# A change to a kernel

A Trainium2 kernel in Tile for eight cores. Each change is traced through the code before it is run; then its result is given, and at the end why.

## The inputs

From the reference program:

~~~python
D_MODEL = 1024
BATCH = 1
SEQ = 512
DEPTH = 2
HEAD_DIM = 128
N_MEM_TOK = 256
MEM_HEADS = 4
MEM_W = MEM_HEADS * HEAD_DIM
A_GROUPS = ((128, 1), (512, 4), (2048, 16))
N_A_GROUPS = len(A_GROUPS)
A_HEADS = 8
A_W = A_HEADS * HEAD_DIM
B_Q_HEADS = 8
B_KV_HEADS = 2
B_GROUP = B_Q_HEADS // B_KV_HEADS
B_W = B_Q_HEADS * HEAD_DIM
B_KV_W = B_KV_HEADS * HEAD_DIM
MIX_W = A_W
BRANCH_W = MIX_W + MEM_W
IN_A = 3 * N_A_GROUPS * A_W + MEM_W + BRANCH_W
IN_B = B_W + 2 * B_KV_W + MEM_W + BRANCH_W
ROPE_THETA = 500000.0
ROT_DIM_A = HEAD_DIM // 4
AXIAL_THETA = 10000.0
GRID_W = 64
Q_BLOCK = 128
EPS = 1e-6
N_A = (DEPTH + 1) // 2
N_B = DEPTH // 2
kernel_name = 'hybrid_dilated_axial_gqa_encoder'
_drawn_inputs = setup_float32
def setup_float32(seed: int = 0) -> dict:
    key = jax.random.key(0)
    ks = jax.random.split(key, 16)
    nrm = jax.random.normal
    f32 = jnp.float32
    return {
        'x': nrm(ks[0], (BATCH, SEQ, D_MODEL), f32),
        'mem': nrm(ks[1], (BATCH, N_MEM_TOK, D_MODEL), f32),
        'norm_g': 1.0 + 0.01 * nrm(ks[2], (DEPTH, D_MODEL), f32),
        'mem_norm_g': 1.0 + 0.01 * nrm(ks[3], (DEPTH, D_MODEL), f32),
        'w_mem_kv': nrm(ks[4], (DEPTH, D_MODEL, 2 * MEM_W), f32) * D_MODEL ** -0.5,
        'mem_qn_g': 1.0 + 0.01 * nrm(ks[5], (DEPTH, HEAD_DIM), f32),
        'mem_kn_g': 1.0 + 0.01 * nrm(ks[6], (DEPTH, HEAD_DIM), f32),
        'w_out': nrm(ks[7], (DEPTH, BRANCH_W, D_MODEL), f32) * BRANCH_W ** -0.5,
        'w_in_a': nrm(ks[8], (N_A, D_MODEL, IN_A), f32) * D_MODEL ** -0.5,
        'qn_a': 1.0 + 0.01 * nrm(ks[9], (N_A, N_A_GROUPS, HEAD_DIM), f32),
        'kn_a': 1.0 + 0.01 * nrm(ks[10], (N_A, N_A_GROUPS, HEAD_DIM), f32),
        'w_in_b': nrm(ks[11], (N_B, D_MODEL, IN_B), f32) * D_MODEL ** -0.5,
        'qn_b': 1.0 + 0.01 * nrm(ks[12], (N_B, HEAD_DIM), f32),
        'kn_b': 1.0 + 0.01 * nrm(ks[13], (N_B, HEAD_DIM), f32),
    }
def setup_float32(seed=0):
    import zlib
    import numpy as np
    out = dict(_drawn_inputs(seed))
    spreads = {}
    factors = {'norm_g': 8.0,
     'mem_norm_g': 8.0,
     'mem_qn_g': 8.0,
     'mem_kn_g': 8.0,
     'qn_a': 8.0,
     'kn_a': 8.0,
     'qn_b': 8.0,
     'kn_b': 8.0}
    for name, (base, spread) in spreads.items():
        noise = np.random.default_rng([zlib.crc32(name.encode()), seed]).standard_normal(out[name].shape)
        drawn = base * np.exp(spread * noise) if base else spread * noise
        out[name] = __import__('jax').numpy.asarray(drawn.astype(out[name].dtype))
    for name, factor in factors.items():
        out[name] = (out[name] * factor).astype(out[name].dtype)
    return out
def setup_inputs():
    return {k: jnp.asarray(v).astype(jnp.bfloat16) for k, v in setup_float32(0).items()}
~~~

## The kernel

This version passes the check below. Parts that the changes do not touch are left out, as marked.

~~~python
import numpy as np
import concourse.bass as bass
from concourse import mybir
BF = mybir.dt.bfloat16
F32 = mybir.dt.float32
FR = mybir.dt.float32r
FH = mybir.dt.float16
AF = mybir.ActivationFunctionType
ALU = mybir.AluOpType
AX = mybir.AxisListType
RG = [list(range(8))]
EPS = 1e-6
NEG = -1e30
QS = 128.0 ** -0.5
def input_shard_spec():
    return {}
def _bf16(a):
    import ml_dtypes
    return np.ascontiguousarray(np.asarray(a, np.float32).astype(ml_dtypes.bfloat16))
def _angles(pos, dim, theta):
    inv = theta ** (-np.arange(0, dim, 2, dtype=np.float32) / np.float32(dim))
    return pos.astype(np.float32)[:, None] * inv[None, :].astype(np.float32)
def _tables():
    S = 512
# ... lines 25 to 57 left out
def kernel(tc, ins, outs):
    nc = tc.nc
    PE, ACT, DVE, POOL, SP = nc.tensor, nc.scalar, nc.vector, nc.gpsimd, nc.sync
# ... lines 61 to 65 left out
    with tc.sbuf_pool(name="sb", bufs=1) as sb, tc.psum_pool(name="ps", bufs=1) as pp, tc.manual_schedule():
        def psum(tag, bufs, dt=F32, w=512):
            return pp.tile([128, w], dt, name=tag, tag=tag, bufs=bufs)
        onesh = sb.tile([128, 128], FH, name="onesh")
        zh = sb.tile([128, 512], FH, name="zh")
        DVE.memset(zh[:], 0.0)
        DVE.memset(onesh[:], 1.0)
        spin_ = psum("o", 1)
        def spin(n, w=512, t=None):
            t = spin_ if t is None else t
            for _ in range(n):
                PE.matmul(t[:, 0:w], onesh[:], zh[:, 0:w], start=True, stop=True, skip_group_check=True)
# ... lines 78 to 81 left out
        xt = sb.tile([128, 4, 1024], BF, name="xt", tag="xt")
        cbf = sb.tile([128, 768], BF, name="cbf")
        gv1 = sb.tile([16, 128], BF, name="gv1")
        gva = sb.tile([6, 128], BF, name="gva")
        gvb = sb.tile([22, 128], BF, name="gvb")
        c32 = sb.tile([128, 280], F32, name="c32")
        cbfm = sb.tile([128, 516], BF, name="cbfm")
        memt = sb.tile([128, 2, 1024], BF, name="memt")
        rb = sb.tile([128, 256], F32, name="rb")
        xo = sb.tile([128, 512], BF, name="xo")
        ACT.dma_start(out=cbf[:, 0:256], in_=cbfd[:, 0:256])
        ACT.dma_start(out=gv1[:], in_=ins["norm_g"].rearrange("l (j p) -> (l j) p", p=128))
        POOL.dma_start(out=gva[0:3, :], in_=ins["qn_a"][0])
        POOL.dma_start(out=gva[3:6, :], in_=ins["kn_a"][0])
# ... lines 96 to 105 left out
        def load_pair(src3, c0, c1):
            st_ = sb.tile([128, 2, 8, 128], BF, name="stg", tag="stg", bufs=3)
            SP.dma_start(out=st_[:, 0], in_=src3[:, :, bass.ds(c0, 128)])
            SP.dma_start(out=st_[:, 1], in_=src3[:, :, bass.ds(c1, 128)])
            return st_
        def cast(dst, st_, engs=(POOL, POOL)):
            for u in range(2):
                (engs[u].copy if engs[u] is ACT else engs[u].tensor_copy)(dst[:, :, u * 128:u * 128 + 128], st_[:, u])
        def load_wb(name, lo, hi, **kw):
            t = sb.tile([128, 2, 4, hi - lo], BF, name=name, **kw)
            for h in range(2):
                SP.dma_start(out=t[:, h], in_=wbd[:, h, :, lo:hi])
            return t
        wqk_ = sb.tile([128, 3, 8, 256], FR, name="wqk", tag="big")
        wqk = [wqk_[:, g] for g in range(3)]
        wv_ = sb.tile([128, 3, 8, 256], FR, name="wv3", tag="big2")
        wvg, wv23 = wv_[:, 0], wv_[:, 1]
        wmm = sb.tile([128, 8, 256], FR, name="wmm")
        wkv1 = sb.tile([128, 2, 8, 128], BF, name="wkv1")
        hm = (pid_s // 2) * 128
        own = pid_s * 128
        SP.dma_start(out=xt[:, 0, :], in_=x[0, 0:128, :])
        st0 = load_pair(wa, own, own + 3072)
        SP.dma_start(out=xt[:, 1, :], in_=x[0, 128:256, :])
        SP.dma_start(out=c32[:], in_=c32d[:, :])
# ... lines 131 to 137 left out
        kvg16 = sb.tile([128, 8, 256], FH, name="kvg16")
        yg = sb.tile([128, 8, 64], FH, name="yg")
        ymg = sb.tile([128, 8, 64], FH, name="ymg")
        KT = sb.tile([128, 2, 8, 64], FH, name="KT")
        VB = sb.tile([128, 4, 256], FH, name="VB")
        col = tc.collective(replica_groups=RG, shared_outs=[kvg16[:], yg[:], ymg[:], KT[:], VB[:]], sems=4)
        cc = col.__enter__()
        sem_kv, sem_ym, sem_y, sem_b = cc.sems
        ones32 = sb.tile([128, 2], F32, name="ones32")
        POOL.memset(ones32[:], 1.0)
        c40 = sb.tile([128, 1], F32, name="c40")
        POOL.memset(c40[:], 40.0)
        idh = sb.tile([128, 128], FH, name="idh")
        id32 = sb.tile([128, 128], F32, name="id32")
        pair_ = sb.tile([128, 2, 64], F32, name="pair")
        ident32 = id32[:]
        ng32 = sb.tile([128, 2, 8], F32, name="ng32")
        mg32 = sb.tile([128, 2, 8], F32, name="mg32")
        gg = sb.tile([128, 12], F32, name="gg")
        gbr = sb.tile([128, 448], F32, name="gbr")
        TA = sb.tile([128, 4, 3, 2, 32], F32, name="TA", tag="TA")
        TB = sb.tile([128, 4, 3, 2, 32], F32, name="TB", tag="TB")
# ... lines 160 to 164 left out
        junk = sb.tile([128, 1024], BF, name="junk")
        ss = sb.tile([128, 8], F32, name="ss")
        rr = sb.tile([128, 8], F32, name="rr")
        er = sb.tile([128, 8], F32, name="er")
        lnr = sb.tile([128, 8], F32, name="lnr")
        xgT = sb.tile([128, 8, 512], FR, name="xgT", tag="x16")
        def stats(lo, hi):
            DVE.tensor_scalar(ss[:, lo:hi], ss[:, lo:hi], 1.0 / 1024, EPS, op0=ALU.mult, op1=ALU.add)
            ACT.activation(lnr[:, lo:hi], ss[:, lo:hi], AF.Ln)
            ACT.activation(rr[:, lo:hi], lnr[:, lo:hi], AF.Exp, scale=-0.5)
            DVE.tensor_scalar(er[:, lo:hi], ss[:, lo:hi], EPS, None, op0=ALU.mult)
        def xtile(i):
            for jh in range(2):
                t = psum("S" if i % 2 else "tr", 2, BF, 1024)
                for j in range(4):
                    c = (jh * 4 + j) * 128
                    PE.transpose(t[:, j * 128:(j + 1) * 128], xt[:, i, c:c + 128], ident)
                DVE.tensor_tensor(xgT[:, jh * 4:jh * 4 + 4, i * 128:(i + 1) * 128],
                                  t[:, 0:512].rearrange("p (a b) -> p a b", a=4),
                                  ng32[:, 0, jh * 4:jh * 4 + 4].unsqueeze(2).broadcast_to([128, 4, 128]), op=ALU.mult)
        def xsq(i):
            ACT.activation(junk[:], xt[:, i, :], AF.Square, accum_out=ss[:, i:i + 1])
        qT = [sb.tile([128, 512], FR, name=f"qT{g}", tag=f"qT{g}") for g in range(3)]
        kT = [sb.tile([128, 512], FR, name=f"kT{g}", tag=f"kT{g}") for g in range(3)]
        def rstd(dst, src, eps_ap, sc=1.0 / 128):
            DVE.scalar_tensor_tensor(dst, src, sc, eps_ap, op0=ALU.mult, op1=ALU.add)
            ACT.activation(dst, dst, AF.Ln)
            ACT.activation(dst, dst, AF.Exp, scale=-0.5)
        def qk_half(g, tp, t, ps):
            i = tp * 2 + t
            for j in range(8):
                PE.matmul(ps[:, t * 256:t * 256 + 256], xgT[:, j, i * 128:(i + 1) * 128], wqk[g][:, j, :],
                          start=(j == 0), stop=(j == 7))
        def qk_mm(g, tp):
            ps = psum("pj", 3)
            for t in range(2):
                qk_half(g, tp, t, ps)
            return ps
        def qk_sq(ps):
            sq = sb.tile([128, 4], F32, name="sq", tag="sq", bufs=2)
            for u in range(4):
                ACT.activation(junk[:, 0:128], ps[:, u * 128:u * 128 + 128], AF.Square, accum_out=sq[:, u:u + 1])
            return sq
        def qk_rstd(tp, sq):
            rq = sb.tile([128, 4], F32, name="rq", tag="rq", bufs=2)
            rstd(rq[:].rearrange("p (a b) -> p a b", a=2), sq[:].rearrange("p (a b) -> p a b", a=2),
                 er[:, tp * 2:tp * 2 + 2].unsqueeze(2).broadcast_to([128, 2, 2]))
            return rq
        def qk_rope(g, tp, ps, rq):
            qk = sb.tile([128, 2, 2, 128], F32, name="qk", tag="qk", bufs=3)
            DVE.tensor_tensor(qk[:].rearrange("p a b c -> p (a b) c"), ps[:].rearrange("p (a c) -> p a c", a=4),
                              rq[:].unsqueeze(2).broadcast_to([128, 4, 128]), op=ALU.mult)
            r1 = sb.tile([128, 2, 2, 32], F32, name="r1", tag="r1", bufs=2)
            r2 = sb.tile([128, 2, 2, 32], F32, name="r2", tag="r2", bufs=2)
            DVE.tensor_tensor(r1[:], qk[:, :, :, 0:32], TA[:, tp * 2:tp * 2 + 2, g], op=ALU.mult)
            for hf in range(2):
                DVE.tensor_tensor(r2[:, :, :, 16 * hf:16 * hf + 16], qk[:, :, :, 16 - 16 * hf:32 - 16 * hf],
                                  TB[:, tp * 2:tp * 2 + 2, g, :, 16 * hf:16 * hf + 16], op=ALU.mult)
            DVE.tensor_tensor(qk[:, :, :, 0:32], r1[:], r2[:], op=ALU.add)
            return qk
        def qk_tr(g, tp, qk):
            tq = psum("tr", 2)
            for u in range(2):
                for t in range(2):
                    PE.transpose(tq[:, u * 256 + t * 128:u * 256 + t * 128 + 128], qk[:, t, u, :], ident32)
            return tq
        def qk_out(g, tp, tq):
            DVE.tensor_scalar(kT[g][:, tp * 256:tp * 256 + 256], tq[:, 256:512], gg[:, 3 + g:4 + g], None, op0=ALU.mult)
            ACT.activation(qT[g][:, tp * 256:tp * 256 + 256], tq[:, 0:256], AF.Copy, scale=gg[:, g:g + 1])
# ... lines 234 to 236 left out
        def tables(lo, hi, DVE=DVE):
            n = hi - lo
            DVE.tensor_tensor(TAv[:, :, lo:hi], cA[:, 0].unsqueeze(2).broadcast_to([128, 4, n, 32]), g6[:, lo:hi].unsqueeze(1).broadcast_to([128, 4, n, 32]), op=ALU.mult)
            for hf in range(2):
                DVE.tensor_tensor(TBv[:, :, lo:hi, 16 * hf:16 * hf + 16], cA[:, 1, :, 16 * hf:16 * hf + 16].unsqueeze(2).broadcast_to([128, 4, n, 16]),
                                  g6[:, lo:hi, 16 - 16 * hf:32 - 16 * hf].unsqueeze(1).broadcast_to([128, 4, n, 16]), op=ALU.mult)
# ... lines 243 to 288 left out
        SP.dma_start(out=cbf[:, 256:768], in_=cbfd[:, 256:768])
        SP.dma_start(out=cbfm[:], in_=cbfd[:, 768:1284])
        def step(g, tp, old):
            ps = qk_mm(g, tp)
            tq = qk_tr(*old)
            sq = qk_sq(ps)
            rq = qk_rstd(tp, sq)
            qk_out(old[0], old[1], tq)
            return qk_rope(g, tp, ps, rq)
# ... lines 298 to 300 left out
        dsel = sb.tile([128, 4, 128], F32, name="dsel", tag="dsel")
# ... lines 302 to 304 left out
        xm = sb.tile([128, 8, 256], FR, name="xm", tag="xt")
        rm = sb.tile([128, 2], F32, name="rm")
        em = sb.tile([128, 2], F32, name="em")
# ... lines 308 to 313 left out
        SP.dma_start(out=wkv1[:, 0], in_=wk1[:, :, bass.ds(hm, 128)])
        SP.dma_start(out=wkv1[:, 1], in_=wk1[:, :, bass.ds(hm + 512, 128)])
        rres = sb.tile([128, 4], F32, name="rres")
# ... lines 317 to 325 left out
        wbkv = load_wb("wbkv", 1024, 1536)
        vg = sb.tile([128, 4, 256], FH, name="vg", tag="v1")
        v23 = sb.tile([128, 4, 256], FH, name="v23")
        def v_half(i, ps, u):
            o_ = (i % 2) * 256
            for j in range(8):
                lt = xgT[:, j, i::4] if u else xgT[:, j, i * 128:(i + 1) * 128]
                PE.matmul(ps[:, o_:o_ + 256], lt, (wv23 if u else wvg)[:, j, :], start=(j == 0), stop=(j == 7))
        def va_evac(i, ps, eng):
            if eng is ACT:
                for t in range(2):
                    ACT.activation(vg[:, i + t, :], ps[:, t * 256:t * 256 + 256], AF.Copy, scale=rr[:, i + t:i + t + 1])
            else:
                DVE.tensor_tensor(vg[:, i:i + 2, :], ps[:].rearrange("p (a b) -> p a b", a=2),
                                  rr[:, i:i + 2].unsqueeze(2).broadcast_to([128, 2, 256]), op=ALU.mult)
        def vb_evac(i, ps):
            o_ = (i % 2) * 256
            ACT.activation(v23[:, i, :], ps[:, o_:o_ + 256], AF.Copy, scale=rres[:, i:i + 1])
        def sig_a(g_ap, tmp_tag, shape):
            e = sb.tile(shape, F32, name="sgm_" + tmp_tag, tag={"a": "sga", "m": "sgm"}[tmp_tag])
            DVE.tensor_scalar(e[:], g_ap, -1.0, 40.0, op0=ALU.mult, op1=ALU.min)
            return e
        def sig_b(e):
            ACT.activation(e[:], e[:], AF.Exp)
            ACT.activation(e[:], e[:], AF.Ln, bias=1.0)
            ACT.activation(e[:], e[:], AF.Exp, scale=-1.0)
        nM = sb.tile([128, 4], F32, name="nM")
        nM2 = sb.tile([128, 4, 2], F32, name="nM2")
        D = sb.tile([128, 128, 4], BF, name="D", tag="D")
        def smax(d):
            S1 = psum("S", 2)
            PE.matmul(S1[:], ident, mk1(d), start=True, stop=False)
            PE.matmul(S1[:], qT[0][:, d::4], kT[0][:], start=False, stop=True)
            DVE.tensor_reduce(nM2[:, d, 0:1], S1[:], axis=AX.X, op=ALU.max)
            S2 = psum("S", 2)
            PE.matmul(S2[:, 0:256], ident, cbf[:, 256:512], start=True, stop=False, skip_group_check=True)
            for g in (1, 2):
                PE.matmul(S2[:, (g - 1) * 128:g * 128], qT[g][:, d::4], kT[g][:, d::4], start=False, stop=True, skip_group_check=True)
            DVE.tensor_reduce(nM2[:, d, 1:2], S2[:, 0:256], axis=AX.X, op=ALU.max)
            DVE.tensor_reduce(nM[:, d:d + 1], nM2[:, d, :], axis=AX.X, op=ALU.max, negate=True)
            DVE.tensor_scalar(D[:, :, d], ident, nM[:, d:d + 1], None, op0=ALU.mult)
        gsT = sb.tile([128, 512], FH, name="gsT", tag="gsT")
        gs = sb.tile([128, 4, 128], FH, name="gs", tag="gs")
        mT0 = sb.tile([128, 8, 256], FR, name="mT0", tag="mT")
        mT1 = sb.tile([128, 8, 128], FH, name="mT1")
        k0 = sb.tile([128, 256], FR, name="k0")
        v0 = sb.tile([128, 2, 128], FH, name="v0")
        kv16 = sb.tile([128, 2, 128], FH, name="kv16")
        mraw = sb.tile([128, 2, 8, 128], BF, name="mraw", tag="PT")
        def mem_tr(i):
            for jh in range(2):
                t = psum("S", 2, BF, 1024)
                for j in range(4):
                    c = (jh * 4 + j) * 128
                    PE.transpose(t[:, j * 128:(j + 1) * 128], memt[:, i, c:c + 128], ident)
                ACT.copy(mraw[:, i, jh * 4:jh * 4 + 4, :], t[:, 0:512].rearrange("p (a b) -> p a b", a=4))
        def mem_gain(i):
            for l in ((1, 0) if i == 0 else (0,)):
                d_ = mT1[:] if l else mT0[:, :, i * 128:i * 128 + 128]
                POOL.tensor_tensor(d_, mraw[:, i], mg32[:, l, :].unsqueeze(2).broadcast_to([128, 8, 128]), op=ALU.mult)
        def mkv_mm(l, i, ps):
            for j in range(8):
                if l:
                    for u in range(2):
                        PE.matmul(ps[:, u * 128:u * 128 + 128], mT1[:, j, :], wkv1[:, u, j, :], start=(j == 0 and u == 0), stop=(j == 7), skip_group_check=True)
                else:
                    PE.matmul(ps[:, 0:256], mT0[:, j, i * 128:i * 128 + 128], wv_[:, 2, j, :], start=(j == 0), stop=(j == 7))
        def mkv_evac(l, i, ps):
            sq = sb.tile([128, 4], F32, name="sq", tag="sq", bufs=2)
            ACT.activation(junk[:, 0:128], ps[:, 0:128], AF.Square, accum_out=sq[:, 0:1])
            rq = sb.tile([128, 4], F32, name="rq", tag="rq", bufs=2)
            rstd(rq[:, 0:1], sq[:, 0:1], er[:, 4 + i:5 + i])
            km = sb.tile([128, 128], F32, name="km", tag="km", bufs=2)
            return km, lambda: DVE.tensor_scalar(km[:], ps[:, 0:128], rq[:, 0:1], None, op0=ALU.mult)
        def mkv_v(l, i, ps):
            ACT.activation(kv16[:, 1, :] if l else v0[:, i, :], ps[:, 128:256], AF.Copy, scale=rr[:, 4 + i:5 + i])
        def mkv_tr(l, i, km):
            tq = psum("tr", 2)
            PE.transpose(tq[:, 0:128], km[:], ident32)
            DVE.tensor_scalar(kv16[:, 0, :] if l else k0[:, i * 128:i * 128 + 128], tq[:, 0:128], gg[:, 8 + l:9 + l], None, op0=ALU.mult)
# ... lines 406 to 450 left out
        vb_evac(3, pb)
        pq = psum("pj", 3)
        for t in range(2):
            for j in range(8):
                PE.matmul(pq[:, t * 256:t * 256 + 256], xm[:, j, t * 128:(t + 1) * 128], wmm[:, j, :], start=(j == 0), stop=(j == 7))
        Df = D[:].rearrange("p l d -> p (l d)")
        wo0 = sb.tile([128, 12, 1024], BF, name="wo0", tag="big")
        SP.dma_start(out=wo0[:], in_=ins["w_out"][0].rearrange("(j p) c -> p j c", p=128))
        for h in range(2):
            SP.dma_start(out=rb[64 * h:64 * h + 64, :], in_=rbd[bass.ds(pid_s * 64, 64), :])
            SP.dma_start(out=xo[64 * h:64 * h + 64, :], in_=x[0, bass.ds(pid_s * 64, 64), 512 * h:512 * h + 512])
        wbq = load_wb("wbq", 0, 1024, tag="x16")
        gsm = sb.tile([128, 2, 128], FH, name="gsm")
        gsmT = sb.tile([128, 256], FH, name="gsmT")
        qmT = sb.tile([128, 256], FR, name="qmT")
        PT = sb.tile([128, 4, 512], FH, name="PT", tag="PT")
# ... lines 467 to 484 left out
        def pv_mm(i):
            lo = 64 if i == 0 else 0
            hi = 192 if i == 3 else 256
            q0 = 128 * i - 64
            for dst, a1, a2, a3 in ((dn, onesh[:], onesh[:], onesh[:]), (oT, vg[:, i, 0:128], v23[:, i, 0:128], v23[:, i, 128:256])):
                PE.matmul(dst[:, q0 + lo:q0 + hi], a1, PT[:, i, lo:hi], start=(i == 0), stop=False, skip_group_check=True)
                PE.matmul(dst[:, i::4], a2, PT[:, i, 256:384], start=False, stop=False, skip_group_check=True)
                PE.matmul(dst[:, i::4], a3, PT[:, i, 384:512], start=False, stop=(i == 3), skip_group_check=True)
# ... lines 493 to 495 left out
        sq = sb.tile([128, 4], F32, name="sq", tag="sq", bufs=2)
        for t in range(2):
            ACT.activation(junk[:, 0:128], psv[:, t, 0, :], AF.Square, accum_out=sq[:, t:t + 1])
        rq = sb.tile([128, 4], F32, name="rq", tag="rq", bufs=2)
        rstd(rq[:, 0:2], sq[:, 0:2], em[:])
        qm = sb.tile([128, 2, 128], F32, name="qm", tag="qm")
        DVE.tensor_tensor(qm[:], psv[:, :, 0, :], rq[:, 0:2].unsqueeze(2).broadcast_to([128, 2, 128]), op=ALU.mult)
        grm = sb.tile([128, 2, 128], F32, name="grm", tag="grm")
# ... lines 504 to 523 left out
        S = psum("S", 2)
        for t in range(2):
            PE.matmul(S[:, t * 256:t * 256 + 256], qmT[:, t * 128:(t + 1) * 128], k0[:], start=True, stop=True)
        nMm = sb.tile([128, 2], F32, name="nMm")
        DVE.tensor_reduce(nMm[:], S[:, 0:512].rearrange("p (t k) -> p t k", t=2), axis=AX.X, op=ALU.max, negate=True)
        Dm = sb.tile([128, 2, 128], BF, name="Dm", tag="Dm")
# ... lines 530 to 533 left out
        wbg = sb.tile([128, 2, 4, 1536], BF, name="wbg", tag="big2")
        TAB = sb.tile([128, 2, 2, 128], F32, name="TAB", tag="sga")
# ... lines 536 to 542 left out
        PTm = sb.tile([128, 512], FH, name="PTm", tag="PTm")
# ... lines 544 to 564 left out
        ytm = sb.tile([128, 256], F32, name="ytm", tag="qm")
        rdm = sb.tile([128, 256], F32, name="rdm", tag="grm")
        ym = sb.tile([128, 8, 64], FH, name="ym")
# ... lines 568 to 574 left out
        y = sb.tile([128, 512], FH, name="y")
        yt = sb.tile([128, 512], F32, name="yt", tag="dsel")
        rd = [sb.tile([128, 256], F32, name=f"rd{u}", tag=("gr", "TA")[u]) for u in range(2)]
# ... lines 578 to 582 left out
        for u in range(2):
            DVE.tensor_tensor(y[:, u * 256:u * 256 + 256], yt[:, u * 256:u * 256 + 256], rd[u][:], op=ALU.mult)
        n_y = cc.remote_dma_broadcast_einops(yg[:], y[:].rearrange("p (s t) -> p s t", s=8), remote_sem=sem_y, rearrange="R p S f -> S p R f")
        POOL.memset(wbg[:, 0, 0, 0:2], 0.0)
        SP.dma_start(out=wbg[:, 0], in_=wbd[:, 0, :, 2048:3584])
        pm1 = psum("S", 2)
        mkv_mm(1, 0, pm1)
        sspin = psum("S", 2)
        spin(4, t=sspin)
        km1, f1 = mkv_evac(1, 0, pm1)
        f1()
        mkv_v(1, 0, pm1)
        ACT.dma_start(out=wbg[:, 1], in_=wbd[:, 1, :, 2048:3584])
        spin(2, t=sspin)
        mkv_tr(1, 0, km1)
        cc.wait_inc(sem_ym, n_ym, acquire=[ymg[:]])
        yms = sb.tile([128, 4, 64], FH, name="yms")
        POOL.tensor_copy(yms[:].unsqueeze(2), ymg[:].rearrange("p (m h) t -> p m h t", h=2)[:, :, bass.ds(pid_g // 4, 1), :])
        n_kv = cc.remote_dma_broadcast_einops(kvg16[:], kv16[:].rearrange("p a b -> p (a b)"), remote_sem=sem_kv, repeat="R p f -> S p R f")
        cc.wait_inc(sem_y, n_y, acquire=[yg[:]])
        DVE.tensor_tensor(pair_[:], ident[:, 0:64].unsqueeze(1).broadcast_to([128, 2, 64]), ident[:, 64:128].unsqueeze(1).broadcast_to([128, 2, 64]), op=ALU.add)
        pair = pair_[:].rearrange("p a b -> p (a b)")
        def outproj(acc, ylist, w):
            for n_, k in enumerate([8, 9, 10, 11, 0, 1, 2, 3, 4, 5, 6, 7]):
                for h in range(2):
                    PE.matmul(acc[64 * h:64 * h + 64, :], ylist[k], w[:, k, 512 * h:512 * h + 512],
                              start=(n_ == 0), stop=(n_ == 11), skip_group_check=True)
        acc = psum("pj", 3)
        outproj(acc, [yms[:, k, :] for k in range(0)] + [yg[:, k, :] for k in range(8)] + [yms[:, k, :] for k in range(4)], wo0)
        x1 = sb.tile([128, 512], F32, name="x1")
        x1h = sb.tile([128, 512], FH, name="x1h", tag="gs")
        DVE.tensor_tensor(x1h[:], acc[:], xo[:], op=ALU.add)
        s1 = sb.tile([128, 1], F32, name="s1")
        spin(4, 256)
        th = psum("tr", 2, FH, 1024)
        for jj in range(4):
            PE.transpose(th[:, jj * 128:(jj + 1) * 128], x1h[:, jj * 128:(jj + 1) * 128], idh[:])
        ACT.activation(junk[:, 0:512], x1h[:], AF.Square, accum_out=s1[:])
        hT = sb.tile([128, 2, 4, 64], FH, name="hT")
        DVE.tensor_tensor(hT[:], th[:, 0:512].rearrange("p (j h t) -> p h j t", j=4, h=2),
                          ng32[:, 1, :].rearrange("p (h j) -> p h j", h=2).unsqueeze(3).broadcast_to([128, 2, 4, 64]), op=ALU.mult)
        spin(4, 256)
        tp_ = psum("tr", 2)
        PE.matmul(tp_[:, 0:1], pair, s1[:], start=True, stop=True)
        rs = sb.tile([128, 1], F32, name="rs")
        er1 = sb.tile([128, 1], F32, name="er1")
        DVE.tensor_scalar(rs[:], tp_[:, 0:1], 1.0 / 1024, EPS, op0=ALU.mult, op1=ALU.add)
        DVE.tensor_scalar(er1[:], rs[:], EPS, None, op0=ALU.mult)
        ACT.activation(rs[:], rs[:], AF.Ln)
        ACT.activation(rs[:], rs[:], AF.Exp, scale=-0.5)
        dg = sb.tile([64, 64], FH, name="dg")
        DVE.tensor_scalar(dg[:], ident[0:64, 0:64], rs[0:64, :], None, op0=ALU.mult)
        DVE.tensor_tensor(x1[:], acc[:], xo[:], op=ALU.add)
        def proj2(acc_ap, w, c0, c1, n):
            for k in range(8):
                for hh, c in ((0, c0), (1, c1)):
                    PE.matmul(acc_ap[64 * hh:64 * hh + 64, 0:n], hT[:, k // 4, k % 4, :], w[:, k // 4, k % 4, c:c + n],
                              start=(k == 0), stop=(k == 7), skip_group_check=True)
        def normrope(dst, src, n, p0, qk, rope):
            s = slice(p0, 128)
            sqb = sb.tile([128, 4], F32, name="sq", tag="sq", bufs=2)
            for u in range(n):
                ACT.activation(junk[s, 0:128], src[s, u * 128:u * 128 + 128], AF.Square, accum_out=sqb[s, u:u + 1])
            rqb = sb.tile([128, 4], F32, name="rq", tag="rq", bufs=2)
            def factor():
                DVE.scalar_tensor_tensor(sqb[s, 0:n], sqb[s, 0:n], 1.0 / 128, er1[s, :].broadcast_to([128 - p0, n]), op0=ALU.mult, op1=ALU.add)
                ACT.activation(rqb[s, 0:n], sqb[s, 0:n], AF.Ln)
                ACT.activation(rqb[s, 0:n], rqb[s, 0:n], AF.Exp, scale=-0.5)
            sv = src[s, 0:n * 128].rearrange("p (a c) -> p a c", a=n)
            bc = rqb[s, 0:n].unsqueeze(2).broadcast_to([128 - p0, n, 128])
            if not rope:
                factor()
                return lambda: DVE.tensor_tensor(dst[s], sv, bc, op=ALU.mult)
            ta = sb.tile([128, 4, 128], F32, name="tab", tag="qT1")
            tb = sb.tile([128, 4, 128], F32, name="tbb", tag="qT2")
            factor()
            DVE.tensor_tensor(ta[s, 0:n], sv, TAB[s, 0, qk].unsqueeze(1).broadcast_to([128 - p0, n, 128]), op=ALU.mult)
            for hf in range(2):
                DVE.tensor_tensor(tb[s, 0:n, 64 * hf:64 * hf + 64], sv[:, :, 64 - 64 * hf:128 - 64 * hf],
                                  TAB[s, 1, qk, 64 * hf:64 * hf + 64].unsqueeze(1).broadcast_to([128 - p0, n, 64]), op=ALU.mult)
            DVE.tensor_tensor(ta[s, 0:n], ta[s, 0:n], tb[s, 0:n], op=ALU.add)
            DVE.tensor_tensor(dst[s], ta[s, 0:n], bc, op=ALU.mult)
        kvp = psum("pj", 3)
        proj2(kvp, wbkv, 256, 0, 256)
        rsb = psum("tr", 2)
        PE.matmul(rsb[:, 0:64], onesh[0:64, :], dg[:], start=True, stop=True)
        vb = sb.tile([64, 256], FH, name="vb")
        kb = sb.tile([128, 2, 128], FH, name="kb")
        qp = psum("pj", 3)
        proj2(qp, wbq, 0, 512, 512)
        rsc = sb.tile([128, 64], F32, name="rsc")
        hTn = sb.tile([128, 2, 4, 64], FH, name="hTn")
        normrope(kb, kvp, 2, 64, 1, True)
        ACT.copy(rsc[:], rsb[:, 0:64])
        POOL.tensor_tensor(hTn[:].rearrange("p h j t -> p (h j) t"), hT[:].rearrange("p h j t -> p (h j) t"),
                           rsc[:].unsqueeze(1).broadcast_to([128, 8, 64]), op=ALU.mult)
        ACT.activation(vb[:], kvp[0:64, 0:256], AF.Copy, scale=rs[0:64, :])
        n_b = cc.remote_dma_broadcast_einops(VB[:], vb[:], remote_sem=sem_b, repeat="R (p j) f -> S (R p) j f", sizes={"p": 16, "j": 4})
        tk = psum("tr", 2, FH, 1024)
        for h in range(2):
            PE.transpose(tk[:, h * 64:h * 64 + 64], kb[64:128, h, :], idh[64:128, 64:128])
        kbT = sb.tile([128, 128], FH, name="kbT")
        DVE.tensor_copy(kbT[:], tk[:, 0:128])
        mp = psum("pj", 3)
        proj2(mp, wbm, 0, 256, 256)
        n_b += cc.remote_dma_broadcast_einops(KT[:], kbT[:].rearrange("p (h t) -> p h t", h=2), remote_sem=sem_b, repeat="R p h t -> S p h R t")
        qb = sb.tile([128, 4, 128], FH, name="qb", tag="v1")
        normrope(qb, qp, 4, 0, 0, True)
        wo1 = sb.tile([128, 12, 1024], BF, name="wo1", tag="big")
        ACT.dma_start(out=wo1[:], in_=ins["w_out"][1].rearrange("(j p) c -> p j c", p=128))
        gp1 = psum("S", 2)
        gp2 = psum("S", 2)
        def gates(b0, b1):
            for b in range(b0, b1):
                for k in range(8):
                    PE.matmul((gp1 if b < 8 else gp2)[:, (b % 8) * 64:(b % 8) * 64 + 64], wbg[:, k // 4, k % 4, b * 128:b * 128 + 128], hTn[:, k // 4, k % 4, :],
                              start=(k == 0), stop=(k == 7), skip_group_check=True)
        gates(0, 8)
        qmb = sb.tile([128, 2, 128], FH, name="qmb")
        qm_mul = normrope(qmb, mp, 2, 0, 0, False)
        eB = sb.tile([128, 512], F32, name="eB", tag="TB")
        eBm = sb.tile([128, 256], F32, name="eBm", tag="sgm")
        DVE.tensor_scalar(eB[:], gp1[:], -1.0, 40.0, op0=ALU.mult, op1=ALU.min)
        tk = psum("tr", 2, FH, 1024)
        for u in range(4):
            PE.transpose(tk[:, u * 128:u * 128 + 128], qb[:, u, :], idh[:])
        QT = sb.tile([128, 2, 4, 64], FH, name="QT", tag="gsT")
        DVE.tensor_copy(QT[:], tk[:, 0:512].rearrange("p (u h t) -> p h u t", u=4, h=2))
        QTf = QT[:].rearrange("p h u t -> p h (u t)")
        qm_mul()
        for a_ in (dict(), dict(bias=1.0), dict(scale=-1.0)):
            ACT.activation(eB[:], eB[:], AF.Ln if a_.get("bias") else AF.Exp, **a_)
        tk = psum("tr", 2, FH, 1024)
        for u in range(2):
            PE.transpose(tk[:, u * 128:u * 128 + 128], qmb[:, u, :], idh[:])
        QmT = sb.tile([128, 2, 2, 64], FH, name="QmT")
        ACT.activation(QmT[:], tk[:, 0:256].rearrange("p (u h t) -> p h u t", u=2, h=2), AF.Copy, scale=gg[:, 7:8])
        cc.wait_inc(sem_b, n_b, acquire=[KT[:], VB[:]])
        cc.wait_inc(sem_kv, n_kv, acquire=[kvg16[:]])
        col.__exit__(None, None, None)
        xa = sb.tile([128, 2, 8, 256], BF, name="xa", tag="xt")
        col = tc.collective(replica_groups=RG, shared_outs=[xa[:]], sems=2)
        cc = col.__enter__()
        sem_x = cc.sems
        nMq = [sb.tile([128, 2], F32, name=f"nMq{h}") for h in range(2)]
        Dq = [sb.tile([128, 2, 128], BF, name=f"Dq{h}", tag=("D", "Dq1")[h]) for h in range(2)]
        k1v = kvg16[:].rearrange("p (m s) (a e) -> p m s a e", s=2, a=2)
        for h in range(2):
            for t in range(2):
                Sq = psum("pj", 3)
                PE.matmul(Sq[:], QT[:, h, t * 2:t * 2 + 2, :].rearrange("p a b -> p (a b)"),
                          KT[:, h].rearrange("p r t -> p (r t)"), start=True, stop=True)
                DVE.tensor_reduce(nMq[h][:, t:t + 1], Sq[:], axis=AX.X, op=ALU.max, negate=True)
                if h + t == 1:
                    gates(8 + 2 * h, 10 + 2 * h)
            DVE.tensor_tensor(Dq[h][:], ident.unsqueeze(1).broadcast_to([128, 2, 128]), nMq[h][:].unsqueeze(2).broadcast_to([128, 2, 128]), op=ALU.mult)
        ACT.activation(eBm[:], gp2[:, 0:256], AF.Relu, bias=c40[:, 0:1])
        ACT.activation(eBm[:], eBm[:], AF.Exp, scale=-1.0, bias=c40[:, 0:1])
        ACT.activation(eBm[:], eBm[:], AF.Ln, bias=1.0)
        ACT.activation(eBm[:], eBm[:], AF.Exp, scale=-1.0)
        Sm = [psum("tr", 2) for _ in range(2)]
        nMb = sb.tile([128, 2], F32, name="nMb")
        Db = sb.tile([128, 2, 128], BF, name="Db", tag="Dm")
        gsB = sb.tile([128, 768], FH, name="gsB")
        PB = [sb.tile([128, 4, 256], FH, name=f"PB{h}", tag=f"kT{h}") for h in range(2)]
        PTb = sb.tile([128, 512], FH, name="PTb", tag="PTm")
        def stb(h, jp):
            st = psum("pj", 3)
            PE.matmul(st[:].rearrange("p (a b) -> p a b", a=2), ones, Dq[h][:].rearrange("p t q -> p (t q)").unsqueeze(1).broadcast_to([128, 2, 256]),
                      start=True, stop=False, skip_group_check=True)
            for a in range(2):
                PE.matmul(st[:, a * 256:a * 256 + 256], KT[:, h].rearrange("p r t -> p (r t)")[:, jp * 2 + a::4], QTf[:, h, :], start=False, stop=True, skip_group_check=True)
            ACT.activation(PB[h][:, jp * 2:jp * 2 + 2, :].rearrange("p a b -> p (a b)"), st[:], AF.Exp)
        def pvb(h, j):
            PE.matmul(ob[h][:, 256:512], onesh[:], PB[h][:, j, :], start=(j == 0), stop=(j == 3), skip_group_check=True)
            PE.matmul(ob[h][:, 0:256], VB[:, j, h * 128:h * 128 + 128], PB[h][:, j, :], start=False, stop=(j == 3), skip_group_check=True)
        yBh = [sb.tile([128, 4, 64], FH, name=f"yB{h}", tag=f"yB{h}") for h in range(3)]
        yt2 = [sb.tile([128, 256], F32, name=f"yt2{h}", tag=("dsel", "gr")[h]) for h in range(2)]
        rd2 = [sb.tile([128, 256], F32, name=f"rd2{h}", tag=("kT2", "qT0")[h]) for h in range(2)]
        def ychain(h):
            ACT.activation(rd2[h][:], ob[h][:, 256:512], AF.Ln)
            ACT.activation(rd2[h][:], rd2[h][:], AF.Exp, scale=-1.0)
            DVE.tensor_tensor(yt2[h][:], ob[h][:, 0:256], gsB[:, h * 256:h * 256 + 256], op=ALU.mult)
            DVE.tensor_tensor(yBh[h][:].rearrange("p a b -> p (a b)"), yt2[h][:], rd2[h][:], op=ALU.mult)
# ... lines 767 to 802 left out
        ytb = sb.tile([128, 256], F32, name="ytb", tag="qm")
        rdb = sb.tile([128, 256], F32, name="rdb", tag="grm")
# ... lines 805 to 808 left out
        x2 = sb.tile([128, 2, 256], BF, name="x2")
        ov = out[0].rearrange("(r t) (h u f) -> t h u r f", r=8, h=2, u=2)
        ns = []
        accs = [psum("pj", 3) for _ in range(2)]
        def outb(u, ks):
            for k in ks:
                for h in range(2):
                    PE.matmul(accs[u][64 * h:64 * h + 64, 0:256], yBh[k // 4][:, k % 4, :], wo1[:, k, 512 * h + 256 * u:512 * h + 256 * u + 256],
                              start=(k == 0), stop=(k == 11), skip_group_check=True)
        for u in range(2):
            outb(u, range(4))
        outb(0, range(4, 8))
        for u in range(2):
            outb(u, range(8 - 4 * u, 12))
            acc = accs[u]
            DVE.tensor_tensor(x2[:, u], acc[:, 0:256], x1[:, 256 * u:256 * u + 256], op=ALU.add)
            ns.append(cc.remote_dma_broadcast_einops(xa[:, u], x2[:, u], remote_sem=sem_x[u], repeat="R p f -> S p R f"))
        for u in range(2):
            cc.wait_inc(sem_x[u], ns[u], acquire=[xa[:, u]])
            SP.dma_start(out=ov[:, 0, u], in_=xa[0:64, u])
            ACT.dma_start(out=ov[:, 1, u], in_=xa[64:128, u])
        col.__exit__(None, None, None)
~~~

## The check

Each version is built for the chip and then run in the instruction-level simulator with its race detector on. The run must end, and the outputs must be finite and agree with the reference within bounds. A version can fail by a data race, a semaphore race, a deadlock, NaN or inf, wrong values, a read of memory that it has not written, or a refusal by the build. The simulator fills memory that was never written with NaN and refuses most reads of bytes that still belong to an earlier tile. Tile gives a tile its slot at its first write; tiles of one tag take their slots in the order in which the code first writes them, while other ready work may be reordered; a deadlock over slots is found when the kernel is built.

## Change 1, to the kernel above

~~~diff
--- before.py
+++ after.py
@@ -116,8 +116,12 @@
             for h in range(2):
                 SP.dma_start(out=t[:, h], in_=wbd[:, h, :, lo:hi])
             return t
-        wqk_ = sb.tile([128, 3, 8, 256], FR, name="wqk", tag="big")
-        wqk = [wqk_[:, g] for g in range(3)]
+        wqk = [sb.tile([128, 8, 256], FR, name=f"wqk{g}", tag=f"bw{g}") for g in range(3)]
+        def load_wo(l, eng):
+            w = [sb.tile([128, 4, 1024], BF, name=f"wo{l}{g}", tag=f"bw{g}") for g in range(3)]
+            for g in range(3):
+                eng.dma_start(out=w[g][:], in_=ins["w_out"][l].rearrange("(j p) c -> p j c", p=128)[:, 4 * g:4 * g + 4])
+            return w
         wv_ = sb.tile([128, 3, 8, 256], FR, name="wv3", tag="big2")
         wvg, wv23 = wv_[:, 0], wv_[:, 1]
         wmm = sb.tile([128, 8, 256], FR, name="wmm")
@@ -454,8 +458,7 @@
             for j in range(8):
                 PE.matmul(pq[:, t * 256:t * 256 + 256], xm[:, j, t * 128:(t + 1) * 128], wmm[:, j, :], start=(j == 0), stop=(j == 7))
         Df = D[:].rearrange("p l d -> p (l d)")
-        wo0 = sb.tile([128, 12, 1024], BF, name="wo0", tag="big")
-        SP.dma_start(out=wo0[:], in_=ins["w_out"][0].rearrange("(j p) c -> p j c", p=128))
+        wo0 = load_wo(0, SP)
         for h in range(2):
             SP.dma_start(out=rb[64 * h:64 * h + 64, :], in_=rbd[bass.ds(pid_s * 64, 64), :])
             SP.dma_start(out=xo[64 * h:64 * h + 64, :], in_=x[0, bass.ds(pid_s * 64, 64), 512 * h:512 * h + 512])
@@ -587,7 +590,7 @@
         SP.dma_start(out=wbg[:, 0], in_=wbd[:, 0, :, 2048:3584])
         pm1 = psum("S", 2)
         mkv_mm(1, 0, pm1)
-        sspin = psum("S", 2)
+        sspin = psum("pj", 3)
         spin(4, t=sspin)
         km1, f1 = mkv_evac(1, 0, pm1)
         f1()
@@ -598,32 +601,54 @@
         cc.wait_inc(sem_ym, n_ym, acquire=[ymg[:]])
         yms = sb.tile([128, 4, 64], FH, name="yms")
         POOL.tensor_copy(yms[:].unsqueeze(2), ymg[:].rearrange("p (m h) t -> p m h t", h=2)[:, :, bass.ds(pid_g // 4, 1), :])
-        n_kv = cc.remote_dma_broadcast_einops(kvg16[:], kv16[:].rearrange("p a b -> p (a b)"), remote_sem=sem_kv, repeat="R p f -> S p R f")
         cc.wait_inc(sem_y, n_y, acquire=[yg[:]])
         DVE.tensor_tensor(pair_[:], ident[:, 0:64].unsqueeze(1).broadcast_to([128, 2, 64]), ident[:, 64:128].unsqueeze(1).broadcast_to([128, 2, 64]), op=ALU.add)
         pair = pair_[:].rearrange("p a b -> p (a b)")
-        def outproj(acc, ylist, w):
-            for n_, k in enumerate([8, 9, 10, 11, 0, 1, 2, 3, 4, 5, 6, 7]):
+        ylist = [yg[:, k, :] for k in range(8)] + [yms[:, k, :] for k in range(4)]
+        KO = [8, 9, 10, 11, 0, 1, 2, 3, 4, 5, 6, 7]
+        def outa(u, ks):
+            for k in ks:
                 for h in range(2):
-                    PE.matmul(acc[64 * h:64 * h + 64, :], ylist[k], w[:, k, 512 * h:512 * h + 512],
-                              start=(n_ == 0), stop=(n_ == 11), skip_group_check=True)
-        acc = psum("pj", 3)
-        outproj(acc, [yms[:, k, :] for k in range(0)] + [yg[:, k, :] for k in range(8)] + [yms[:, k, :] for k in range(4)], wo0)
+                    c = 512 * h + 256 * u
+                    PE.matmul(acca[u][64 * h:64 * h + 64, 0:256], ylist[k], wo0[k // 4][:, k % 4, c:c + 256],
+                              start=(k == 8), stop=(k == 7), skip_group_check=True)
         x1 = sb.tile([128, 512], F32, name="x1")
-        x1h = sb.tile([128, 512], FH, name="x1h", tag="gs")
-        DVE.tensor_tensor(x1h[:], acc[:], xo[:], op=ALU.add)
-        s1 = sb.tile([128, 1], F32, name="s1")
-        spin(4, 256)
-        th = psum("tr", 2, FH, 1024)
-        for jj in range(4):
-            PE.transpose(th[:, jj * 128:(jj + 1) * 128], x1h[:, jj * 128:(jj + 1) * 128], idh[:])
-        ACT.activation(junk[:, 0:512], x1h[:], AF.Square, accum_out=s1[:])
-        hT = sb.tile([128, 2, 4, 64], FH, name="hT")
-        DVE.tensor_tensor(hT[:], th[:, 0:512].rearrange("p (j h t) -> p h j t", j=4, h=2),
-                          ng32[:, 1, :].rearrange("p (h j) -> p h j", h=2).unsqueeze(3).broadcast_to([128, 2, 4, 64]), op=ALU.mult)
-        spin(4, 256)
+        x1h = [sb.tile([128, 256], FH, name=f"x1h{u}", tag=("gs", "gsT")[u]) for u in range(2)]
+        hT = [sb.tile([128, 2, 2, 64], FH, name=f"hT{u}") for u in range(2)]
+        s1 = [sb.tile([128, 1], F32, name=f"s1{u}") for u in range(2)]
+        def x1_evac(u):
+            DVE.tensor_tensor(x1h[u][:], acca[u][:, 0:256], xo[:, 256 * u:256 * u + 256], op=ALU.add)
+            ACT.activation(junk[:, 0:256], x1h[u][:], AF.Square, accum_out=s1[u][:])
+        def x1_tr(u):
+            th = psum("tr", 2, FH, 1024)
+            for jj in range(2):
+                PE.transpose(th[:, jj * 128:(jj + 1) * 128], x1h[u][:, jj * 128:(jj + 1) * 128], idh[:])
+            DVE.tensor_tensor(hT[u][:], th[:, 0:256].rearrange("p (j h t) -> p h j t", j=2, h=2),
+                              ng32[:, 1, :].rearrange("p (h j) -> p h j", h=2)[:, :, 2 * u:2 * u + 2].unsqueeze(3).broadcast_to([128, 2, 2, 64]), op=ALU.mult)
+        def hTk(k):
+            return hT[(k % 4) // 2][:, k // 4, k % 2, :]
+        def proj2(acc_ap, w, c0, c1, n, us=(0, 1)):
+            for u in us:
+                for k in (2 * u, 2 * u + 1, 4 + 2 * u, 5 + 2 * u):
+                    for hh, c in ((0, c0), (1, c1)):
+                        PE.matmul(acc_ap[64 * hh:64 * hh + 64, 0:n], hTk(k), w[:, k // 4, k % 4, c:c + n],
+                                  start=(k == 0), stop=(k == 7), skip_group_check=True)
+        acca = [psum("S", 2) for _ in range(2)]
+        outa(0, KO)
+        x1_evac(0)
+        outa(1, KO[:8])
+        x1_tr(0)
+        outa(1, KO[8:])
+        x1_evac(1)
+        kvp = psum("pj", 3)
+        proj2(kvp, wbkv, 256, 0, 256, (0,))
+        x1_tr(1)
+        qps = [psum("pj", 3) for _ in range(2)]
+        proj2(qps[0], wbq, 0, 512, 256, (0,))
         tp_ = psum("tr", 2)
-        PE.matmul(tp_[:, 0:1], pair, s1[:], start=True, stop=True)
+        for u in range(2):
+            PE.matmul(tp_[:, 0:1], pair, s1[u][:], start=(u == 0), stop=(u == 1))
+        proj2(kvp, wbkv, 256, 0, 256, (1,))
         rs = sb.tile([128, 1], F32, name="rs")
         er1 = sb.tile([128, 1], F32, name="er1")
         DVE.tensor_scalar(rs[:], tp_[:, 0:1], 1.0 / 1024, EPS, op0=ALU.mult, op1=ALU.add)
@@ -632,12 +657,6 @@
         ACT.activation(rs[:], rs[:], AF.Exp, scale=-0.5)
         dg = sb.tile([64, 64], FH, name="dg")
         DVE.tensor_scalar(dg[:], ident[0:64, 0:64], rs[0:64, :], None, op0=ALU.mult)
-        DVE.tensor_tensor(x1[:], acc[:], xo[:], op=ALU.add)
-        def proj2(acc_ap, w, c0, c1, n):
-            for k in range(8):
-                for hh, c in ((0, c0), (1, c1)):
-                    PE.matmul(acc_ap[64 * hh:64 * hh + 64, 0:n], hT[:, k // 4, k % 4, :], w[:, k // 4, k % 4, c:c + n],
-                              start=(k == 0), stop=(k == 7), skip_group_check=True)
         def normrope(dst, src, n, p0, qk, rope):
             s = slice(p0, 128)
             sqb = sb.tile([128, 4], F32, name="sq", tag="sq", bufs=2)
@@ -653,8 +672,8 @@
             if not rope:
                 factor()
                 return lambda: DVE.tensor_tensor(dst[s], sv, bc, op=ALU.mult)
-            ta = sb.tile([128, 4, 128], F32, name="tab", tag="qT1")
-            tb = sb.tile([128, 4, 128], F32, name="tbb", tag="qT2")
+            ta = sb.tile([128, 2, 128], F32, name="tab", tag="qT1")
+            tb = sb.tile([128, 2, 128], F32, name="tbb", tag="qT2")
             factor()
             DVE.tensor_tensor(ta[s, 0:n], sv, TAB[s, 0, qk].unsqueeze(1).broadcast_to([128 - p0, n, 128]), op=ALU.mult)
             for hf in range(2):
@@ -662,20 +681,20 @@
                                   TAB[s, 1, qk, 64 * hf:64 * hf + 64].unsqueeze(1).broadcast_to([128 - p0, n, 64]), op=ALU.mult)
             DVE.tensor_tensor(ta[s, 0:n], ta[s, 0:n], tb[s, 0:n], op=ALU.add)
             DVE.tensor_tensor(dst[s], ta[s, 0:n], bc, op=ALU.mult)
-        kvp = psum("pj", 3)
-        proj2(kvp, wbkv, 256, 0, 256)
+        proj2(qps[0], wbq, 0, 512, 256, (1,))
         rsb = psum("tr", 2)
         PE.matmul(rsb[:, 0:64], onesh[0:64, :], dg[:], start=True, stop=True)
         vb = sb.tile([64, 256], FH, name="vb")
         kb = sb.tile([128, 2, 128], FH, name="kb")
-        qp = psum("pj", 3)
-        proj2(qp, wbq, 0, 512, 512)
+        proj2(qps[1], wbq, 256, 768, 256)
         rsc = sb.tile([128, 64], F32, name="rsc")
         hTn = sb.tile([128, 2, 4, 64], FH, name="hTn")
         normrope(kb, kvp, 2, 64, 1, True)
+        for u in range(2):
+            DVE.tensor_tensor(x1[:, 256 * u:256 * u + 256], acca[u][:, 0:256], xo[:, 256 * u:256 * u + 256], op=ALU.add)
         ACT.copy(rsc[:], rsb[:, 0:64])
-        POOL.tensor_tensor(hTn[:].rearrange("p h j t -> p (h j) t"), hT[:].rearrange("p h j t -> p (h j) t"),
-                           rsc[:].unsqueeze(1).broadcast_to([128, 8, 64]), op=ALU.mult)
+        for u in range(2):
+            POOL.tensor_tensor(hTn[:, :, 2 * u:2 * u + 2, :], hT[u][:], rsc[:].unsqueeze(1).unsqueeze(1).broadcast_to([128, 2, 2, 64]), op=ALU.mult)
         ACT.activation(vb[:], kvp[0:64, 0:256], AF.Copy, scale=rs[0:64, :])
         n_b = cc.remote_dma_broadcast_einops(VB[:], vb[:], remote_sem=sem_b, repeat="R (p j) f -> S (R p) j f", sizes={"p": 16, "j": 4})
         tk = psum("tr", 2, FH, 1024)
@@ -686,10 +705,11 @@
         mp = psum("pj", 3)
         proj2(mp, wbm, 0, 256, 256)
         n_b += cc.remote_dma_broadcast_einops(KT[:], kbT[:].rearrange("p (h t) -> p h t", h=2), remote_sem=sem_b, repeat="R p h t -> S p h R t")
-        qb = sb.tile([128, 4, 128], FH, name="qb", tag="v1")
-        normrope(qb, qp, 4, 0, 0, True)
-        wo1 = sb.tile([128, 12, 1024], BF, name="wo1", tag="big")
-        ACT.dma_start(out=wo1[:], in_=ins["w_out"][1].rearrange("(j p) c -> p j c", p=128))
+        n_kv = cc.remote_dma_broadcast_einops(kvg16[:], kv16[:].rearrange("p a b -> p (a b)"), remote_sem=sem_kv, repeat="R p f -> S p R f")
+        qb = [sb.tile([128, 2, 128], FH, name=f"qb{p_}", tag=("v1", "dsel")[p_]) for p_ in range(2)]
+        for p_ in range(2):
+            normrope(qb[p_], qps[p_], 2, 0, 0, True)
+        wo1 = load_wo(1, ACT)
         gp1 = psum("S", 2)
         gp2 = psum("S", 2)
         def gates(b0, b1):
@@ -697,26 +717,23 @@
                 for k in range(8):
                     PE.matmul((gp1 if b < 8 else gp2)[:, (b % 8) * 64:(b % 8) * 64 + 64], wbg[:, k // 4, k % 4, b * 128:b * 128 + 128], hTn[:, k // 4, k % 4, :],
                               start=(k == 0), stop=(k == 7), skip_group_check=True)
-        gates(0, 8)
         qmb = sb.tile([128, 2, 128], FH, name="qmb")
         qm_mul = normrope(qmb, mp, 2, 0, 0, False)
-        eB = sb.tile([128, 512], F32, name="eB", tag="TB")
-        eBm = sb.tile([128, 256], F32, name="eBm", tag="sgm")
-        DVE.tensor_scalar(eB[:], gp1[:], -1.0, 40.0, op0=ALU.mult, op1=ALU.min)
         tk = psum("tr", 2, FH, 1024)
-        for u in range(4):
-            PE.transpose(tk[:, u * 128:u * 128 + 128], qb[:, u, :], idh[:])
         QT = sb.tile([128, 2, 4, 64], FH, name="QT", tag="gsT")
+        for p_ in range(2):
+            gates(4 * p_, 4 * p_ + 4)
+            for u in range(2):
+                PE.transpose(tk[:, (p_ * 2 + u) * 128:(p_ * 2 + u) * 128 + 128], qb[p_][:, u, :], idh[:])
         DVE.tensor_copy(QT[:], tk[:, 0:512].rearrange("p (u h t) -> p h u t", u=4, h=2))
         QTf = QT[:].rearrange("p h u t -> p h (u t)")
         qm_mul()
-        for a_ in (dict(), dict(bias=1.0), dict(scale=-1.0)):
-            ACT.activation(eB[:], eB[:], AF.Ln if a_.get("bias") else AF.Exp, **a_)
-        tk = psum("tr", 2, FH, 1024)
-        for u in range(2):
-            PE.transpose(tk[:, u * 128:u * 128 + 128], qmb[:, u, :], idh[:])
+        tkm = psum("tr", 2, FH, 1024)
         QmT = sb.tile([128, 2, 2, 64], FH, name="QmT")
-        ACT.activation(QmT[:], tk[:, 0:256].rearrange("p (u h t) -> p h u t", u=2, h=2), AF.Copy, scale=gg[:, 7:8])
+        eB = sb.tile([128, 512], F32, name="eB", tag="TB")
+        eBm = sb.tile([128, 256], F32, name="eBm", tag="sgm")
+        ACT.activation(eB[:], gp1[:], AF.Relu, bias=c40[:, 0:1])
+        ACT.activation(eB[:], eB[:], AF.Exp, scale=-1.0, bias=c40[:, 0:1])
         cc.wait_inc(sem_b, n_b, acquire=[KT[:], VB[:]])
         cc.wait_inc(sem_kv, n_kv, acquire=[kvg16[:]])
         col.__exit__(None, None, None)
@@ -733,6 +750,12 @@
                 PE.matmul(Sq[:], QT[:, h, t * 2:t * 2 + 2, :].rearrange("p a b -> p (a b)"),
                           KT[:, h].rearrange("p r t -> p (r t)"), start=True, stop=True)
                 DVE.tensor_reduce(nMq[h][:, t:t + 1], Sq[:], axis=AX.X, op=ALU.max, negate=True)
+                if h + t == 0:
+                    for u in range(2):
+                        PE.transpose(tkm[:, u * 128:u * 128 + 128], qmb[:, u, :], idh[:])
+                    ACT.activation(QmT[:], tkm[:, 0:256].rearrange("p (u h t) -> p h u t", u=2, h=2), AF.Copy, scale=gg[:, 7:8])
+                    ACT.activation(eB[:], eB[:], AF.Ln, bias=1.0)
+                    ACT.activation(eB[:], eB[:], AF.Exp, scale=-1.0)
                 if h + t == 1:
                     gates(8 + 2 * h, 10 + 2 * h)
             DVE.tensor_tensor(Dq[h][:], ident.unsqueeze(1).broadcast_to([128, 2, 128]), nMq[h][:].unsqueeze(2).broadcast_to([128, 2, 128]), op=ALU.mult)
@@ -813,7 +836,7 @@
         def outb(u, ks):
             for k in ks:
                 for h in range(2):
-                    PE.matmul(accs[u][64 * h:64 * h + 64, 0:256], yBh[k // 4][:, k % 4, :], wo1[:, k, 512 * h + 256 * u:512 * h + 256 * u + 256],
+                    PE.matmul(accs[u][64 * h:64 * h + 64, 0:256], yBh[k // 4][:, k % 4, :], wo1[k // 4][:, k % 4, 512 * h + 256 * u:512 * h + 256 * u + 256],
                               start=(k == 0), stop=(k == 11), skip_group_check=True)
         for u in range(2):
             outb(u, range(4))
~~~

### Trace

1. The hunks, in order.
- `wqk_` (tag `big`) becomes three tiles on tags `bw0..2`; `load_wo` loads w_out into three `[128, 4, 1024]` tiles on the same tags.
- `wo0 = load_wo(0, SP)`.
- `sspin` moves from PSUM tag `S` to `pj`.
- The `kvg16` broadcast moves later. The output projection splits into column halves `acca[u]` (tag `S`), with `x1h[u]` (tags `gs`, `gsT`), `hT[u]` and `s1[u]`. `proj2` gains `us`. The two `spin(4, 256)` are gone.
- The old x1 add and the old `proj2` are removed.
- `tab`/`tbb` shrink to two heads.
- `qp` becomes `qps[0..1]`; the x1 adds and the `hTn` product are split in two.
- The kv send lands after KT's; `qb` becomes two tiles (tags `v1`, `dsel`); `wo1 = load_wo(1, ACT)`.
- Gates interleave with q transposes; `eB` uses Relu; `tkm` is a new name.
- The qmb transposes and eB's Ln/Exp move into the score loop.
- `outb` indexes `wo1[k // 4]`.

2. Weight tiles. Does a split tile change space or contents? `big` was 3·8·256·4 = 24576 bytes; each `bw` slot is 8·256·4 = 8192, and a wo tile is 4·1024·2 = 8192, so the sum is again 24576. Tile g takes `[:, 4 * g:4 * g + 4]` of 1536/128 = 12 row blocks. For k = 0, 5, 11 the readers use (0,0), (1,1), (2,3), which are blocks 0, 5, 11. `wo1` reuses slots whose last reads are `outa`'s matmuls, earlier in PE's order. Casts into `wqk[g]` are in lines left out; `cast` slices `dst[:, :, ...]`, which works on a tile.

3. `sspin` in `pj`. Banks remain 2 (S) + 3 (pj) + 2 (tr) + 1 (o) = 8. Can it hold up later tiles? It is written by the spins only and never read. `pj` is then first written as kvp, qps[0], qps[1], mp. sspin, kvp and qps[0] fill three slots; qps[1] takes sspin's, whose last write precedes on PE. mp needs kvp's, which is freed by `normrope(kb, ...)` and the `vb` copy. Neither reader depends on mp. No cycle.

4. `acca` on `S`. pm1 holds one S slot until `f1`, `mkv_evac`'s Square and `mkv_v` have read it, all issued earlier. acca is last read by the x1 adds after the kb rope; gp1 and gp2 follow on tag S. Could gates block those adds? The adds need only `outa` and `xo`, and kb's rope needs kvp and ACT work that comes before gates. Closed by the order of the lines.

5. Accumulation in `outa`. KO begins with 8, so `start=(k == 8)` is the first matmul and `stop=(k == 7)` the last. For u = 1, `KO[:8]` runs 8..11, 0..3 and `KO[8:]` runs 4..7. The two h outputs lie at partitions 0–63 and 64–127, which are different quadrants; the Trainium skill's PSUM page makes the clear of the bits cover the bank only in the quadrants written. u = 0 and u = 1 have separate banks. Column c = 512h + 256u runs over 0, 512, 256, 768, each 256 wide, matching `xo[:, 256 * u:...]`, which holds columns 512h + … on half h.

6. Transposed halves. `x1h[u]` holds local columns 256u..256u+255, so block jj is j = 2u + jj. `hT[u]` is `[p, h, jj, t]`, with gain `[:, :, 2 * u:2 * u + 2]`, shape `[128, 2, 2]`. `hTk`: k = 0 gives hT[0][:,0,0]; k = 3 gives hT[1][:,0,1]; k = 6 gives hT[1][:,1,0], where j = 2; k = 7 gives hT[1][:,1,1]. All agree with k = 4h + j.

7. Split `proj2`. With `us=(0,)` the order is k = 0, 1, 4, 5, starting at 0; with `(1,)` it is 2, 3, 6, 7, stopping at 7. Between the two halves for kvp, PE writes the `tr` tiles and qps[0], never kvp's bank; for qps[0], PE writes tp_ and kvp. Is any partial sum cleared or read? No clear reaches those banks. kvp is read after its second half, in `normrope(kb, ...)`; qps[0] in its own normrope. qps[0] covers weight columns 0–255 and 512–767, heads 0, 1 and 4, 5; qps[1] covers 256–511 and 768–1023. Slot `p_ * 2 + u` in tk restores the old four-head order.

8. `tr` slots. First writes go th0, th1, tp_, rsb, tk(kb), tk(q), tkm, then Sm. tp_ needs th0 read by `hT[0]`; rsb needs th1 read by `hT[1]`; tk(kb) needs tp_ read by the rs line; tk(q) needs rsb read by `ACT.copy(rsc...)`; tkm needs `kbT`. Every reader is issued before the waiting transposes and depends on nothing after them. Sm's matmuls need QmT anyway, which frees tkm.

9. The sum of squares. s1[0] and s1[1] each cover 256 local columns, and two matmuls with `start=(u == 0)`, `stop=(u == 1)` add them in tp_. `pair` joins the two 64-row halves, giving 1024 features, which matches 1/1024.

10. SBUF tags. `x1h[0]` and `x1h[1]` are 512 bytes in 1024-byte slots; `gsT` then passes to `QT`, whose first write follows. Can `qb[1]` on `dsel` overwrite yt? yt is last read for y, before; `yt2[0]` is written later in `ychain`, after the q transposes have read `qb[1]`. ta and tb are used with n = 2 only, by kb and the two q halves, in the widths given. The extra s1 tile is four bytes.

11. `hTn`. POOL multiplies `hT[u]` `[128, 2, 2, 64]` by rsc broadcast to the same shape; all SBUF operands, legal for POOL. Both halves are written before the first gate reads.

12. `eB`. Relu(g + 40), then exp(40 − that) equals exp(min(−g, 40)), the old value; `c40` is memset to 40. Ln and Exp follow in place on ACT, before gsB can use them (those lines are left out). Each gate group runs k = 0..7 unbroken, so interleaving the transposes, which go to tk's bank, harms no open group.

13. The kv send. Is `kv16` complete and its semaphore its own? Both halves come from `mkv_v` and `mkv_tr`, earlier; only this send uses `sem_kv`. Every core issues all three sends before `cc.wait_inc(sem_b...)`, so no core waits for a send that lies behind its own wait. The acquire of kvg16 still precedes `col.__exit__`.

14. Moved qmb transposes. `qm_mul()` is issued on DVE before the score loop, ahead of the reduce of the first Sq, so PE's transposes at h + t = 0 wait only on earlier work. Sq can take the slots of qps and mp, freed by the ropes and `qm_mul`.

15. Weighing. No step reached a failure. The riskiest new access is the split accumulation in kvp and qps[0] with other work between its halves; the loop `for k in (2 * u, 2 * u + 1, 4 + 2 * u, 5 + 2 * u)`, with its start at 0 and stop at 7, closes it. What remains is the unprinted users of `wqk` and of the `pj` tag. The version is expected to pass.

Verdict before the run: it passes the check (chance of passing: 86 in 100).

### Result

The version passed the check.

## Why change 1 passed

A near version deadlocked:

~~~text
concourse.bass_interp.DeadlockException: Deadlock detected!
Tile wv3_137 (needed by I-406, InstTensorCopy from kernel.py::113) is waiting for a slot of tag 'big2' of pool 'sb' (bufs=1); all of that tag's slots are held by wqk2_136.
Tile stg_524 (needed by I-525, InstDMACopy from kernel.py::108) is waiting for a slot of tag 'stg' (without tag= or offset=, a tile's tag is its name) of pool 'sb' (bufs=3); all of that tag's slots are held by stg_321, stg_355, stg_454.
If the tiles on a line above must be live at the same time, raise bufs= for their tag or give some of them another tag.
[cut]
~~~

From that version to this one:

~~~diff
--- before.py
+++ after.py
@@ -117,7 +117,7 @@
                 SP.dma_start(out=t[:, h], in_=wbd[:, h, :, lo:hi])
             return t
-        wqk = [sb.tile([128, 8, 256], FR, name=f"wqk{g}", tag=f"big{g}") for g in range(3)]
+        wqk = [sb.tile([128, 8, 256], FR, name=f"wqk{g}", tag=f"bw{g}") for g in range(3)]
         def load_wo(l, eng):
-            w = [sb.tile([128, 4, 1024], BF, name=f"wo{l}{g}", tag=f"big{g}") for g in range(3)]
+            w = [sb.tile([128, 4, 1024], BF, name=f"wo{l}{g}", tag=f"bw{g}") for g in range(3)]
             for g in range(3):
                 eng.dma_start(out=w[g][:], in_=ins["w_out"][l].rearrange("(j p) c -> p j c", p=128)[:, 4 * g:4 * g + 4])
~~~

The easiest place to break was the naming of the split weight tiles. `wv_ = sb.tile([128, 3, 8, 256], FR, name="wv3", tag="big2")` already owns `big2`, and `wbg` takes it later. The line that keeps this right is `wqk = [sb.tile([128, 8, 256], FR, name=f"wqk{g}", tag=f"bw{g}") for g in range(3)]`, repeated with `bw{g}` in `load_wo`: `bw0`, `bw1` and `bw2` coincide with no printed tag.

In the near version `f"big{g}"` at g = 2 gives `big2`. Tiles of one tag share its slots (the tile rule in the code's framework), here bufs=1. The message says wv3_137, needed by a copy in `cast`, waits for `big2`, held by wqk2_136. The Q/K matmuls in `qk_half` read wqk2, so its slot is not released until they have run. The second line shows all three `stg` slots held and a further load waiting. Likely the casts that would empty them stand at or behind the blocked copy, and the reads that would release wqk2 need other work behind that; the message is cut and names no full cycle.

The build found it, so there was no program for a chip. In the earlier passing kernel `wqk_` had the single tag `big`, distinct from `big2`. The new version's other moves are closed by the trace's steps, chiefly start at k = 0 and stop at k = 7 in the split `proj2`.

The trace in hindsight. Step 2 came nearest to the deciding place: it recounted 3·8192 = 24576 bytes and the block indices correctly, but compared sizes and readers only. It never asked whether a new tag name equals one in use, `big2` for `wv3`; so the real risk was met without being tested. Step 7, on the halves of `kvp` and `qps[0]`, was named as the riskiest access, and it holds. The result settles the open doubt in steps 2 and 15 about unprinted casts into `wqk[g]` and unprinted users of `pj`. Step 2's casts and step 12's use of `gsB` rested on left-out lines.

To carry over. When one tile is split into several with generated tags, expand every generated name and compare it with each tag already in the pool: with bufs=1, a name such as `big2` that another live tile uses can deadlock the build.
